# A change to a kernel

A Trainium2 kernel in raw Bass. Each change is traced through the code before it is run; then its result is given, and at the end why.

## The inputs

From the reference program:

~~~python
D_MODEL = 1024
BATCH = 1
SEQ = 256
DEPTH = 2
N_MIXERS = 2
N_POOL_GROUPS = 4
POOL_GROUP = D_MODEL // N_POOL_GROUPS
POOL_WINDOWS = (2, 4, 8, 16)
N_HEADS = 16
QK_NOPE = 64
QK_ROPE = 32
V_HEAD = 64
Q_LORA = D_MODEL // 4
KV_LORA = D_MODEL // 8
ROPE_THETA = 10000.0
D_FF = 11 * D_MODEL // 4
Q_BLOCK = 128
EPS = 1e-6
N_MOD = 9
N_POOL_LAYERS = (DEPTH + 1) // 2
N_MLA_LAYERS = DEPTH // 2
ATTN_SCALE = (QK_NOPE + QK_ROPE) ** -0.5
DEPTH_2 = 1
CONV_DIM = 512
CONV_WIDTH = 3
NSA_HEADS = 8
NSA_KV_GROUPS = 2
NSA_HPG = NSA_HEADS // NSA_KV_GROUPS
NSA_HEAD_DIM = 64
NSA_DIM = NSA_HEADS * NSA_HEAD_DIM
CMP_LEN = 32
CMP_STRIDE = 16
CMP_HIDDEN = 256
SLC_LEN = 64
SLC_TOPN = 8
SLC_FORCE_BONUS = 1e6
WINDOW = 512
NSA_QBLOCK = 64
GDN_HEADS = 4
GDN_HEAD_DIM = 128
GDN_DIM = GDN_HEADS * GDN_HEAD_DIM
GDN_CONV = 4
GDN_CHUNK = 64
N_BRANCH = 3
BRANCH_DIM = 512
D_IN = 3 * CONV_DIM + NSA_DIM + 6 * NSA_KV_GROUPS * NSA_HEAD_DIM + 3 * NSA_HEADS + 4 * GDN_DIM + 2 * GDN_HEADS
def setup_inputs(seed=0):
    out = dict(first_inputs(seed))
    for name, value in second_inputs(seed + 1).items():
        if name != "x":
            out[name + "_2"] = value
    return out
def setup_inputs(seed=0):
    import zlib
    import numpy as np
    out = dict(_drawn_inputs(seed))
    spreads = {}
    factors = {'pool_b': 3.349,
     'mla_q_norm': 4.126,
     'norm_mix_2': 5.455,
     'nsa_qk_gain_2': 57.127,
     'cmp_pe_2': 64.0,
     'gdn_a_log_2': 3.159,
     'gdn_out_gain_2': 64.0,
     'b_gate_2': 24.499,
     'norm_ffn_2': 19.041,
     'b_router_group_2': 26.766,
     'b_router_expert_2': 57.524,
     'cmp_w1_2': 3.42,
     'cmp_w2_2': 3.11}
    for name, (base, spread) in spreads.items():
        noise = np.random.default_rng([zlib.crc32(name.encode()), seed]).standard_normal(out[name].shape)
        drawn = base * np.exp(spread * noise) if base else spread * noise
        out[name] = __import__('jax').numpy.asarray(drawn.astype(out[name].dtype))
    for name, factor in factors.items():
        out[name] = (out[name] * factor).astype(out[name].dtype)
    return out
~~~

## The kernel

This version passes the check below. Parts that the changes do not touch are left out, as marked.

~~~python
from contextlib import ExitStack
import concourse.bass as bass
from concourse import mybir
F32 = mybir.dt.float32
F32R = mybir.dt.float32r
ALU = mybir.AluOpType
ACT = mybir.ActivationFunctionType
AX = mybir.AxisListType
P = 128
S = 256
D = 1024
KT = D // P
TT = S // P
SLOT = KT * P
CHUNK = 3 * SLOT
# ... lines 16 to 34 left out
BASE = {}
# ... lines 36 to 39 left out
    BASE[_n] = _at
# ... lines 41 to 52 left out
NFILL = 76
def build(nc, stream, cols_d, ident_d, x_d, masks_d, gain_d, out_d):
    ctx = ExitStack()
    with ctx:
# ... lines 57 to 59 left out
        def sem(name):
            if name not in names:
                names[name] = ctx.enter_context(nc.semaphore(name))
            return names[name]
# ... lines 64 to 82 left out
        psA = ctx.enter_context(nc.psum_tensor("psA", [P, 4, 512], F32))
        psG = ctx.enter_context(nc.psum_tensor("psG", [P, 2, 512], F32))
        psS = ctx.enter_context(nc.psum_tensor("psS", [P, 2, 512], F32))
        ident, ones, before = cst[:, 0:P], cst[:, P:2 * P], cst[:, 2 * P:3 * P]
# ... lines 87 to 96 left out
        def chunk(n, a=0, b=CHUNK):
            return ring[:, n % RING, a:b]
# ... lines 99 to 141 left out
        def band(g, t):
# ... lines 143 to 147 left out
            return chunk(BASE["pool"], at, at + b - a), a, b
        HY = part(0, 4).rearrange("p (h k s) -> p h k s", h=2, k=KT)
        WS = [part(i, 2).rearrange("p (h n) -> p h n", h=2) for i in (4, 6, 8)]
        AP = part(22).rearrange("p (b h s) -> p b h s", b=2, h=2)
        chunk_used, h_ready, x_ready = sem("chunk_used"), sem("h_ready"), sem("x_ready")
        full = [sem(f"chunk_full{j}") for j in range(RING)]
        def arrived(eng, n, i=0):
            if isinstance(i, int):
                eng.wait_ge(full[(n + i) % RING], 16 * ((n + i) // RING + 1))
            else:
                eng.wait_ge(full[n % RING], i * 16 // RING + 16 * (n // RING + 1))
        def take_over(eng, stage):
            arrived(eng, BASE[stage] - 1 + RING)
# ... lines 161 to 169 left out
        def mixed_done(eng, m, t, d):
            if t == 0:
                eng.wait_ge(sem("y_half"), m + 1)
            elif d == 0:
                eng.wait_ge(sem("y_three"), m + 1)
            elif m == 1:
                eng.wait_ge(sem("pool_turn"), 1)
            elif m == 4:
                eng.wait_ge(chunk_used, BASE["mla"] + 7)
# ... lines 179 to 187 left out
        def _(sp):
# ... lines 189 to 195 left out
            for n in range(RING, 2 * RING):
                sp.wait_ge(chunk_used, n + 1 - RING)
# ... lines 198 to 202 left out
            with sp.Fori(2, BASE["moe"] // RING) as r:
                i = r * RING
                for j in range(RING):
                    sp.wait_ge(chunk_used, i + (j + 1 - RING))
                    sp.dma_start(ring[:, j, :], stream[bass.ds(i + j, 1), :, :].rearrange("o p n -> (o p) n")).then_inc(full[j], 16)
            for n in range(whole, BASE["out"] + 2 + RING):
                sp.wait_ge(chunk_used, n + 1 - RING)
# ... lines 210 to 220 left out
            def pair(r, p, final=False):
                free = c + 8 * (p - 1) + 1
                for j in range(8):
                    if j >= n_ring or not final:
                        sp.wait_ge(chunk_used, r * 48 + (free + j))
                    if j >= n_ring:
                        late(r, p, j - n_ring)
                    elif not final:
                        in_ring(r, c + n_ring * (p + 1) + j)
            sp.wait_ge(sem("hyb_acc"), 1)
            for i in range(LATE):
                late(0, 0, i)
            sp.wait_ge(chunk_used, c)
# ... lines 234 to 239 left out
            pair(0, 15, final=True)
# ... lines 241 to 304 left out
        def merged(m, n=1):
            if m < 4:
                return blk(18)[:, m * S:(m + n) * S]
            return H[:, m - 4:m - 4 + n, :].rearrange("p t s -> p (t s)")
# ... lines 309 to 319 left out
        def chunk_ends(s):
            return s == NFILL - 1 or ((s + 1) % 3 == 2 if s <= 40 else (s - 41) % 3 == 2)
# ... lines 322 to 330 left out
        EVAC, _n = {}, {"u_dve": 0, "u_act": 0}
        for _s in range(NFILL):
            _k = kind(_s)[0]
            _e = "u_dve" if _k == "branch" or (_k == "in" and (_s in GDN_TILE or 20 <= _s < 32)) else "u_act"
            if _e == "u_dve" or _k == "gate" or _s % 2 == 1:
                _n[_e] += 1
                EVAC[_s] = _e, _n[_e]
# ... lines 338 to 364 left out
        def _(pe):
            def mm(out, lhsT, rhs, start, stop):
                return nc.tensor.matmul(out, lhsT, rhs, start=start, stop=stop, skip_group_check=True)
# ... lines 368 to 389 left out
            def first_ada(j):
                if j == 5:
                    pe.wait_ge(sem("mod_in"), 16)
                else:
                    arrived(pe, j)
                if j < 4:
                    for k in (2 * j, 2 * j + 1):
                        for i in range(3):
                            a = (3 * (k % 2) + i) * 512
                            last = row(psA[32 * i:32 * i + 32, 0, :], k, chunk(j, a, a + 512), k == 0, k == KT - 1)
                else:
                    for q, k in enumerate(range(6) if j == 4 else (6, 7)):
                        for i in range(2):
                            a, at = (2 * q + i) * S, 32 * (2 * (k % 2) + i)
                            last = row(psA[at:at + 32, 1, 0:S], k, chunk(j, a, a + S), k < 2, k >= KT - 2)
                last.then_inc(sem("mod_sum") if j == 5 else chunk_used, 1)
            def rest_ada():
                arrived(pe, 5)
                for q in range(2):
                    for i in range(4):
                        a = SLOT + (2 * i + q) * S
                        last = row(psA[32 * i:32 * i + 32, 2, 0:S], 2 * i + q, chunk(5, a, a + S), q == 0, q == 1)
                last.then_inc(chunk_used, 1)
# ... lines 413 to 457 left out
            def out_product(c, src, name):
                for k in range(KT - 2):
                    cc, a = c + k // 3, k % 3 * SLOT
                    arrived(pe, cc)
                    for t in range(TT):
                        for d in range(2):
                            last = mm(psA[:, 2 * t + d, :], src(k)[:, t * P:(t + 1) * P],
                                      chunk(cc, a + d * 512, a + d * 512 + 512), start=(k == 0), stop=False)
                    if k % 3 == 2:
                        last.then_inc(chunk_used, 1)
                arrived(pe, c + 2)
                for t in range(TT):
                    for d in range(2):
                        for k in (KT - 2, KT - 1):
                            a = k % 3 * SLOT + d * 512
                            last = mm(psA[:, 2 * t + d, :], src(k)[:, t * P:(t + 1) * P],
                                      chunk(c + 2, a, a + 512), start=False, stop=(k == KT - 1))
                        if t + d == 1:
                            last.then_inc(sem("y_three" if t else "y_half"), 1)
                last.then_inc(sem(name), 1)
            def ffn(t0, nf, layer, na=0, g0=0):
# ... lines 479 to 493 left out
                def down_bank(f, tok, d, first=False, final=False):
                    t = t0 + f
                    for g, h in ((1, 0), (0, 1), (0, 0)):
                        last = mm(psA[:, 2 * tok + d, :], AP[:, t % 2, h, tok * P:(tok + 1) * P],
                                  WD[t % 3][:, g, d * 512:(d + 1) * 512],
                                  start=(first and g == 1), stop=final and g == h == 0)
                    return last
                def down(i, f, first=False):
# ... lines 502 to 504 left out
                    for tok in range(TT):
                        for d in range(2):
                            last = down_bank(f, tok, d, first)
                    last.then_inc(sem("down_done"), 1)
                def last_downs():
# ... lines 510 to 518 left out
                    down_bank(nf - 1, 0, 0, final=True)
                    down_bank(nf - 1, 0, 1, final=True).then_inc(sem("y_half"), 1)
                    down_bank(nf - 1, 1, 0, final=True).then_inc(sem("y_three"), 1)
                    down_bank(nf - 2, 1, 1).then_inc(sem("down_done"), 1)
                    down_bank(nf - 1, 1, 1, final=True).then_inc(sem("down_done"), 1)
# ... lines 524 to 572 left out
                down(0, 0, first=True)
# ... lines 574 to 598 left out
            def pool():
                c = BASE["pool"]
                arrived(pe, c)
                def mapped(g):
                    for k in range(2):
                        pe.wait_ge(sem("h_ve" if g >= 2 else "h_ac"), 2 * (g % 2) + k + 1)
                        a = (2 * g + k) * S
                        for u in range(TT):
                            last = mm(psG[:, g % 2, u * S:(u + 1) * S], H[:, 2 * g + k, u * P:(u + 1) * P],
                                      chunk(c, a, a + S), start=(k == 0 and u == 0), stop=(k == 1))
# ... lines 609 to 617 left out
                def token_major(g, t):
# ... lines 619 to 622 left out
                    if g == 3:
                        last.then_inc(sem("pool_turn" if t else "y_half"), 1)
                    elif g == 1 and t == 1:
                        last.then_inc(sem("y_three"), 1)
# ... lines 627 to 641 left out
                pe.sem_inc(chunk_used, 1)
                token_major(3, 0)
                token_major(3, 1)
            def mla():
                c = BASE["mla"]
                take_over(pe, "mla")
                def latent(m):
                    cc, s = c + m // 3, m % 3
                    arrived(pe, cc)
                    for k in range(KT):
# ... lines 652 to 654 left out
                        last = mm(out, chunk(cc, s * SLOT + k * P, s * SLOT + k * P + P),
                                  H[:, k, :], start=(k == 0), stop=(k == KT - 1))
                    last.then_inc(sem("mla_lat"), 1)
                def query(j):
                    out = psG[:, j, :] if j < 2 else psS[:, 0, :]
                    for e in range(2):
                        h = 2 * j + e
                        cc, a = c + 2 + h // 12, (h % 12) * 256
                        arrived(pe, cc)
                        for k in range(2):
                            last = mm(out[:, e * S:(e + 1) * S], chunk(cc, a + k * P, a + k * P + P), CQN[:, k, :],
                                      start=(e == 0 and k == 0), stop=(k == 1))
                    last.then_inc(sem("mla_qps"), 1)
                def keys(b):
                    for i in range(2):
                        a = SLOT + (2 * b + i) * P
                        last = mm(psA[:, b, i * S:(i + 1) * S], chunk(c + 1, a, a + P), CQN[:, 2, :],
                                  start=(i == 0), stop=True)
                    last.then_inc(sem("mla_kv"), 1)
                def values(i):
# ... lines 675 to 678 left out
                    mm(psS[:, half_, :], CQN[:, 2, t * P:(t + 1) * P], chunk(c + 1, a, a + 512),
# ... lines 680 to 720 left out
                arrived(pe, c + 3)
                pe.wait_ge(sem("mla_sq"), 2)
                mm(psG[:, 0, 0:S], chunk(c + 3, SLOT + 1024, SLOT + 1024 + P), KR, start=True,
# ... lines 724 to 726 left out
                pe.sem_inc(chunk_used, 1)
# ... lines 728 to 744 left out
                for u in range(HEADS):
                    j = (u + 3) // 2
                    if u % 2 == 1 and j < HEADS // 2:
                        pe.wait_ge(sem("mla_kvout"), 8)
                        pe.wait_ge(sem("mla_q"), j)
                        if j in (2, 6):
                            pe.sem_inc(chunk_used, 1)
# ... lines 752 to 759 left out
                pe.sem_inc(chunk_used, 1)
                out_product(c + 4, lambda k: MO[:, k, :], "chunk_used")
            def hybrid():
# ... lines 763 to 770 left out
                def evacuated(s):
                    pe.wait_ge(sem(EVAC[s][0]), EVAC[s][1])
                def fill(s):
# ... lines 774 to 776 left out
                    if 4 <= s < 48 and s % 2 == 0:
                        evacuated(s - 3)
                        if s - 4 in EVAC:
                            evacuated(s - 4)
                    elif 48 <= s < 73:
                        evacuated(45 if s == 48 else s - 1)
                    elif s == 73:
                        pe.wait_ge(sem("branch_lo"), 9)
                    elif s >= 74:
                        evacuated(s - 2)
                    w = WS[s % 3]
# ... lines 788 to 797 left out
                    else:
                        for terms in (((1, 0), (0, 1)), ((0, 0),)):
                            for k in range(KT):
                                for g, h in terms:
                                    last = mm(psG[:, bank, a:a + S], w[:, g, k * P:(k + 1) * P], HY[:, h, k, :],
                                              start=(a == 0 and k == 0 and g == 1),
                                              stop=(g == h == 0 and k == KT - 1))
                    last.then_inc(sem("slot_done"), 1)
                    if s == 1:
                        after("gdn_act", GA, "gt")
                    if chunk_ends(s):
                        pe.sem_inc(chunk_used, 1)
# ... lines 810 to 818 left out
                arrived(pe, c)
                pe.wait_ge(sem("slot_lo"), 1)
                bank, a, n = slot_bank(0)
                def small(k):
                    pe.wait_ge(sem("h_step"), KT * NORMED[6] + (k - 3 if k >= 4 else k + 5))
                    return mm(psS[0:32, 0, 0:S], chunk(c, k * 32, k * 32 + 32), H[:, k, :],
                              start=(k == 4), stop=(k == 3))
                for k in range(KT):
                    pe.wait_ge(sem("hy_hi"), k + 1)
                    for g in (1, 0):
                        mm(psG[:, bank, a:a + S], WS[0][:, g, k * P:(k + 1) * P], HY[:, 0, k, :],
# ... lines 830 to 835 left out
                for k in range(KT):
                    pe.wait_ge(sem("hy_lo"), k + 1)
                    last = mm(psG[:, bank, a:a + S], WS[0][:, 0, k * P:(k + 1) * P], HY[:, 1, k, :],
                              start=False, stop=(k == KT - 1))
                last.then_inc(sem("slot_done"), 1)
# ... lines 841 to 952 left out
                cc = BASE["cmp"]
                after("nsa_dve", SD, "bl")
                after("gdn_act", GA, "nroot")
                for y in range(2):
                    for l in range(16):
                        s, j = y * 4 + l // 4, l % 4
                        q, a = cc + s // 3, (s % 3) * SLOT + j * S
                        if j == 0:
                            arrived(pe, q)
                        last = mm(psS[32 * j:32 * j + 32, y, 0:S], BL[y][:, l, :, :].rearrange("p g c -> p (g c)"),
                                  chunk(q, a, a + S), start=(l < 4), stop=(l >= 12))
# ... lines 964 to 986 left out
                arrived(pe, cc + 2)
                for g in range(2):
                    for k in range(2):
                        a = w2 + (k * 2 + g) * P
                        mm(psS[:, 0, g * NCMP:(g + 1) * NCMP], chunk(cc + 2, a, a + P), HID[:, 0, k, g, :],
                           start=(k == 0), stop=(k == 1))
                for g in range(2):
                    for k in range(2):
                        a = w2 + (4 + k * 2 + g) * P
                        last = mm(psS[0:NCMP, 1, g * P:(g + 1) * P], HID[:, 1, k, g, :], chunk(cc + 2, a, a + P),
# ... lines 997 to 1004 left out
                pe.sem_inc(chunk_used, 3)
# ... lines 1006 to 1063 left out
                            for j, o in enumerate((S, 0, P)):
                                last = nc.tensor.transpose(psS[:, g, j * P:(j + 1) * P],
                                                           NPB[p % 2][:, a + o:a + o + P], ident)
                    last.then_inc(sem("nsa_tr"), 1)
                def product(p):
                    t, y = PAIRS[p]
                    pe.wait_ge(sem("nsa_pt"), p + 1)
                    if p == 0:
                        evacuated(47)
                    elif y == 0:
                        pe.wait_ge(sem("branch_lo"), 5 + t)
                    src = NPTB[p % 2]
                    if y == 0:
                        for g in range(2):
                            last = mm(psG[64 * g:64 * g + 64, 1, 0:S], VGC[:, g, 64 * g:64 * g + 64],
                                      src[0:NCMP, 384 * g:384 * g + S], start=True, stop=False)
                    else:
                        for kt, (o, w) in enumerate(((0, S), (P, P))):
                            for g in range(2):
                                a = 384 * g + S * kt
                                last = mm(psG[64 * g:64 * g + 64, 1, o:S], VG[:, y - 1, kt, 64 * g:64 * g + 64],
                                          src[:, a:a + w], start=False, stop=(y == 2 and kt == 1))
                    last.then_inc(sem("nsa_pv"), 1)
                after("nsa_dve", SD, "ready")
                scores(0)
                scores(1)
                fill(47)
                for p in range(11):
                    fill(48 + 2 * p)
                    turn(p)
                    if p + 2 < 12:
                        scores(p + 2)
                    fill(49 + 2 * p)
                    product(p)
                turn(11)
                fill(70)
                product(11)
# ... lines 1101 to 1108 stand in the diff
                    pe.wait_ge(sem("h_ve" if k >= 4 else "h_ac"), 10)
                    a, r = 2 * SLOT + k * 36, 64 * (k % 2)
                    last = mm(psS[r:r + 36, 0, 0:S], chunk(c, a, a + 36), H[:, k, :], start=(k < 2), stop=(k >= KT - 2))
                last.then_inc(chunk_used, 1)
                idle(4, P)
                pe.wait_ge(sem("rt_lgx"), 1)
                pe.wait_ge(sem("rt_lgy"), 1)
                for t in range(TT):
                    out = psS[:, 0, S + t * 36:S + (t + 1) * 36]
                    last = mm(out, LGX[0:100, t * P:(t + 1) * P], FO[0:100, :], start=True, stop=True)
                last.then_inc(sem("rt_lgt"), 1)
                idle(26, P)
                pe.wait_ge(sem("rt_asg"), 1)
                mm(psS[:, 1, 0:E], before, ASG[:, 0, :], start=True, stop=True)
                mm(psS[:, 1, E:2 * E], before, ASG[:, 1, :], start=False, stop=False)
                mm(psS[:, 1, E:2 * E], ones, ASG[:, 0, :], start=False, stop=True).then_inc(sem("rt_cnt"), 1)
                idle(4, P)
                gather_half(0, 0, 0)
                pe.wait_ge(sem("rt_max1"), 1)
                nc.tensor.transpose(psS[0:1, 0, 0:P], blk(22)[:, 128:129], ident).then_inc(sem("rt_max1t"), 1)
                gather_half(0, 0, 1)
            def gather_half(r, p, b):
                if b == 0:
                    pe.wait_ge(sem("sp_sel"), r * 6 + (p + 1))
                for k in range(4 * b, 4 * b + 4):
                    for t in range(TT):
                        last = mm(psG[:, b, (k % 4) * P:(k % 4 + 1) * P], HTOK[:, t, k * P:(k + 1) * P],
                                  SEL[:, p % 2, t, :], start=(k % 4 == 0 and t == 0), stop=(t == 1))
                last.then_inc(sem("sp_ga"), 1)
            def half(c, g, a=0, n=512):
                a += (g % 6) * 512
                return chunk(c + g // 6, a, a + n)
            def pair_half(r, p, g, a=0, n=512):
                if g < 48 - 6 * LATE:
                    return half(BASE["moe"] + (8 - LATE) * p, g, a, n)
                a += (g % 6) * 512
                return blk(LATE_AT[(g - 48 + 6 * LATE) // 6], 3)[:, a:a + n]
            def half_arrived(r, p, g):
                if g < 48 - 6 * LATE:
                    arrived(pe, BASE["moe"] + (8 - LATE) * p + g // 6, r * (6 * (8 - LATE)))
                else:
                    pe.wait_ge(sem(f"late_{g // 6 - 8 + LATE}"), r * (6 * 16) + 16 * (p + 1))
            def half_used(ins):
                ins.then_inc(chunk_used, 1)
            def sparse():
# ... lines 1154 to 1197 left out
                def scatter(r, p, final=False):
                    pe.wait_ge(sem("sp_ys"), r * 12 + 2 * (p + 1))
                    first = isinstance(r, int) and p == 0
                    for t in range(TT):
                        for d in range(2):
                            for h in (1, 0):
                                last = mm(psA[:, 2 * t + d, :], SELT[:, p % 2, t * P:(t + 1) * P],
                                          YS[:, h, d * 512:(d + 1) * 512], start=(first and h == 1),
                                          stop=(final and h == 0))
                            if final:
# ... lines 1208 to 1227 left out
                scatter(0, NP - 1, final=True)
            def dense():
# ... lines 1230 to 1244 left out
                def step(r, p):
# ... lines 1246 to 1258 left out
                    pe.sem_inc(chunk_used, 5)
                    for h in range(2):
                        for f in range(FE):
                            for e in range(2):
# ... lines 1263 to 1265 left out
                                first = isinstance(r, int) and p == 0 and e == f == 0
                                for t in range(TT):
                                    last = mm(psA[:, 2 * t + h, :], HD[:, e * FE + f, t * P:(t + 1) * P],
                                              pair_half(r, p, g), start=first, stop=(e == 1 and f == FE - 1))
# ... lines 1270 to 1278 left out
                pe.wait_ge(chunk_used, BASE["moe"] + 8 * NP)
                pe.sem_inc(sem("moe_acc"), 4)
            pe.sem_inc(sem("down_done"), 1)
# ... lines 1282 to 1319 left out
        def _(ac):
# ... lines 1321 to 1324 left out
            def weight_parts(i, j, c, t, f):
                arrived(ac, c, j)
                if f >= 2:
                    ac.wait_ge(sem("down_done"), i + (t - 1))
                A(WG[f % 2][:, 0, :], chunk(c, 0, 2 * SLOT), ACT.Copy).then_inc(sem("hi_gu"), 1)
                A(WD[t % 3][:, 0, :], chunk(c, 2 * SLOT, CHUNK), ACT.Copy).then_inc(sem("hi_dn"), 1)
            def high_gate_up(layer, f=0):
                c = BASE[f"ffn{layer}"] + f
                arrived(ac, c)
                A(WG[f][:, 0, :], chunk(c, 0, 2 * SLOT), ACT.Copy).then_inc(sem("hi_gu"), 1)
            def high_down(layer, f=0):
# ... lines 1336 to 1338 left out
                A(WD[t % 3][:, 0, :], chunk(BASE[f"ffn{layer}"] + f, 2 * SLOT, CHUNK), ACT.Copy)\
                    .then_inc(sem("hi_dn"), 1)
            def high_slot(s):
                c, a = slot_at(s)
                arrived(ac, c)
                A(WS[s % 3][:, 0, :], chunk(c, a, a + SLOT), ACT.Copy).then_inc(sem("slot_hi"), 1)
            def high_first(u):
                c, a = BASE["ffn0"], u * SLOT
                arrived(ac, c)
                A(WG[0][:, 0, a:a + SLOT], chunk(c, a, a + SLOT), ACT.Copy).then_inc(sem("hi_first"), 1)
# ... lines 1349 to 1361 left out
            def first_norm():
# ... lines 1363 to 1370 left out
                ac.wait_ge(chunk_used, 4)
# ... lines 1372 to 1382 left out
                ac.sem_inc(sem("hi_gu"), 1)
# ... lines 1384 to 1386 left out
                ac.wait_ge(chunk_used, 6)
                A(ADRN, psA[:, 2, 0:S], ACT.Copy).then_inc(sem("ada_row"), 1)
            def passage(n, layer=None):
# ... lines 1390 to 1409 left out
                for k in range(KT if n not in (1, 4) else 4):
# ... lines 1411 to 1413 left out
                    if n == 6:
                        A(by_tok(HY[:, 0, k, :]), feature(k), ACT.Copy, scale=scale(k)).then_inc(sem("hy_hi"), 1)
# ... lines 1416 to 1531 left out
            def hybrid():
# ... lines 1533 to 1544 left out
                def tick(s):
                    what, r, m = kind(s)
                    ac.wait_ge(sem("slot_done"), s + 1)
                    if what == "gate" and s >= 48:
                        gate(s)
                    if s + 3 < NFILL:
                        high_slot(s + 3)
                    if s in (5, 11):
                        dst, src = UK[:, s // 3 - 1:s // 3 + 1, :], pair(s)
                        A(dst[0:64], src[0:64], ACT.Copy)
                        A(dst[64:P, :, 0:S - 1], src[64:P, :, 1:S], ACT.Copy).then_inc(sem("u_act"), 1)
                    elif s in (17, 19):
                        A(UZ[:, s - 17:s - 15, :], pair(s), ACT.Silu).then_inc(sem("u_act"), 1)
                    elif s in (33, 35):
                        A(UQ[:, s - 33:s - 31, :], pair(s), ACT.Copy).then_inc(sem("u_act"), 1)
                    elif s in (37, 39):
                        A(UKV[:, s - 37:s - 35, :], pair(s), ACT.Copy).then_inc(sem("u_act"), 1)
                    elif what == "gate" and s < 48 and s % 2 == 1:
                        gate(s - 1)
                        gate(s)
                    elif s in (24, 26, 30, 32):
                        t = (24, 26, 30, 32).index(s)
                        ac.wait_ge(sem("ya_ready"), t + 1)
                        A(BM[0][0][:, t, :], CY, ACT.Copy).then_inc(sem("branch_hi"), 1)
                def sigmoids(r, s):
                    ac.wait_ge(sem("u_act"), EVAC[s][1])
# ... lines 1571 to 1587 left out
                ac.wait_ge(*[sem("u_dve"), EVAC[3][1]])
# ... lines 1589 to 1604 left out
                ac.wait_ge(sem("u_dve"), EVAC[9][1])
# ... lines 1606 to 1613 left out
                ac.wait_ge(sem("u_dve"), EVAC[15][1])
# ... lines 1615 to 1634 left out
                ac.wait_ge(sem("u_act"), EVAC[35][1])
# ... lines 1636 to 1649 left out
                ac.wait_ge(sem("u_act"), EVAC[39][1])
# ... lines 1651 to 1667 left out
                def soft(p):
                    t, y = PAIRS[p]
                    ac.wait_ge(sem("nsa_max"), p + 1)
                    for g in range(2):
                        for i in range(TT):
                            a, w = (i * NCMP, NCMP) if y == 0 else ((0, S) if i else (S, P))
                            x = NPB[p % 2][:, 384 * g + a:384 * g + a + w]
                            last = A(x, x, ACT.Exp, bias=NM[p % 2][:, 2 * g + i:2 * g + i + 1],
                                     accum_out=SM[p % 2][:, 2 * g + i:2 * g + i + 1])
                    last.then_inc(sem("nsa_exp"), 1)
                def copy(p):
                    t, y = PAIRS[p]
                    ac.wait_ge(sem("nsa_tr"), p + 1)
                    if p >= 2:
                        ac.wait_ge(sem("nsa_pv"), p - 1)
                    rows, w = (NCMP, S) if y == 0 else (P, 384)
                    A(NPTB[p % 2][0:rows, 0:768].rearrange("p (g s) -> p g s", g=2)[:, :, 0:w],
                      psS[0:rows, 0:2, 0:w], ACT.Copy).then_inc(sem("nsa_pt"), 1)
                def outcome(t):
                    ac.wait_ge(sem("nsa_pv"), 3 * t + 3)
                    A(BM[1][0][:, t, :], psG[:, 1, 0:S], ACT.Copy).then_inc(sem("branch_hi"), 1)
                soft(0)
                tick(47)
                sigmoids(0, 47)
                for p in range(11):
                    tick(48 + 2 * p)
                    copy(p)
                    soft(p + 1)
                    tick(49 + 2 * p)
                    if 49 + 2 * p == 59:
                        sigmoids(2, 59)
                    if p % 3 == 2:
                        outcome(p // 3)
                copy(11)
                tick(70)
                outcome(3)
                nc.scalar.dma_start(blk(21), gain_d).then_inc(sem("gain_in"), 16)
# ... lines 1705 to 1710 stand in the diff
                A(ROUTE[0:1, 1000:1001], eps[0:1, 0:1], ACT.Exp)
                ac.wait_ge(sem("rt_max"), 1)
                A(EX, EX, ACT.Exp).then_inc(sem("rt_exp"), 1)
            def sparse():
                def selected(r, p):
                    ac.wait_ge(sem("sp_st"), r * 2 + (p + 1))
                    A(SELT[:, p % 2, :], psS[:, 1, 0:S], ACT.Copy)
                    for e in range(2):
                        q = slice(64 * e, 64 * e + 64)
                        last = A(GSL[q, p % 2:p % 2 + 1], psS[q, 1, S + e:S + e + 1], ACT.Copy)
                    last.then_inc(sem("sp_stout"), 1)
                def outcome(r, p, h):
                    if h == 0:
                        ac.wait_ge(sem("sp_stout"), r * 2 + (p + 1))
                    if h == 0:
                        ac.wait_ge(sem("sp_dn"), r * 2 + (p + 1))
                    else:
                        ac.wait_ge(chunk_used, r * 16 + (BASE["moe"] + 8 * (p + 1)))
                    A(YS[:, 0, h * 512:(h + 1) * 512], psG[:, h, :], ACT.Copy, scale=GSL[:, p % 2:p % 2 + 1])\
                        .then_inc(sem("sp_yh"), 1)
                def step(r, p):
                    ac.wait_ge(sem("sp_gu"), r * 2 + (p + 1))
                    A(HSIL, psS[:, 0, :], ACT.Silu).then_inc(sem("sp_si"), 1)
                    ac.wait_ge(sem("sp_ht"), r * 2 + (p + 1))
                    A(HT.rearrange("p f s -> p (f s)"), psS[:, 0, :], ACT.Copy).then_inc(sem("sp_htout"), 1)
                    if not isinstance(r, int) or p < NP - 1:
                        selected(r, p + 1)
                    outcome(r, p, 0)
                    outcome(r, p, 1)
                selected(0, 0)
                step(0, 0)
                step(0, 1)
                with ac.Fori(0, NP // 2 - 2) as r:
                    for j in range(2):
                        step(r, 2 + j)
                step(0, NP - 2)
                step(0, NP - 1)
# ... lines 1748 to 1784 left out
        def _(ve):
# ... lines 1786 to 1788 left out
            def ada(g0, c, j, g=0):
                arrived(ve, c, g * (2 * RING))
# ... lines 1791 to 1793 left out
                w = chunk(c).rearrange("p (k m n) -> p k m n", k=per, m=n)
# ... lines 1795 to 1804 left out
                ve.sem_inc(chunk_used, 1)
            def weight_parts(i, c, t, f):
                ve.wait_ge(sem("hi_gu"), i + (t + 1))
                V.tensor_tensor(WG[f % 2][:, 1, :], chunk(c, 0, 2 * SLOT), WG[f % 2][:, 0, :],
                                ALU.subtract).then_inc(sem("lo_gu"), 1)
                ve.wait_ge(sem("hi_dn"), i + (t + 1))
                V.tensor_tensor(WD[t % 3][:, 1, :], chunk(c, 2 * SLOT, CHUNK), WD[t % 3][:, 0, :],
                                ALU.subtract).then_inc(sem("lo_dn"), 1)
                ve.wait_ge(sem("lo_gu"), i + (t + 1))
                ve.wait_ge(sem("lo_dn"), i + (t + 1))
                ve.sem_inc(chunk_used, 1)
# ... lines 1816 to 1827 left out
            def mod_sums(layer, a, n, count):
# ... lines 1829 to 1833 left out
                ve.sem_inc(sem("mod_made"), 1)
# ... lines 1835 to 1839 left out
            def low_gate_up(layer, f=0):
                t = NF * layer + f
                ve.wait_ge(sem("hi_gu"), t + 1)
                V.tensor_tensor(WG[f][:, 1, :], chunk(BASE[f"ffn{layer}"] + f, 0, 2 * SLOT), WG[f][:, 0, :],
                                ALU.subtract).then_inc(sem("lo_gu"), 1)
            def low_down(layer, f=0):
                t = NF * layer + f
                ve.wait_ge(sem("hi_dn"), t + 1)
                V.tensor_tensor(WD[t % 3][:, 1, :], chunk(BASE[f"ffn{layer}"] + f, 2 * SLOT, CHUNK), WD[t % 3][:, 0, :],
                                ALU.subtract).then_inc(sem("lo_dn"), 1)
            def parts_made(layer, f=0):
                ve.wait_ge(sem("lo_gu"), NF * layer + f + 1)
                ve.wait_ge(sem("lo_dn"), NF * layer + f + 1)
                ve.sem_inc(chunk_used, 1)
            def low_slot(s):
                c, a = slot_at(s)
                ve.wait_ge(sem("slot_hi"), s + 1)
                V.tensor_tensor(WS[s % 3][:, 1, :], chunk(c, a, a + SLOT), WS[s % 3][:, 0, :],
                                ALU.subtract).then_inc(sem("slot_lo"), 1)
            def low_first():
                ve.wait_ge(sem("hi_first"), 1)
                V.tensor_tensor(WG[0][:, 1, 0:SLOT], chunk(BASE["ffn0"], 0, SLOT), WG[0][:, 0, 0:SLOT],
                                ALU.subtract).then_inc(sem("lo_first"), 1)
            def low_second():
                c = BASE["ffn0"]
                ve.wait_ge(sem("hi_gu"), 1)
                V.tensor_tensor(WG[0][:, 1, SLOT:2 * SLOT], chunk(c, SLOT, 2 * SLOT), WG[0][:, 0, SLOT:2 * SLOT],
                                ALU.subtract).then_inc(sem("lo_gu"), 1)
# ... lines 1868 to 1871 left out
                ve.wait_ge(chunk_used, 6)
# ... lines 1873 to 1908 left out
            def lows(k, hi, lo, done):
                ve.wait_ge(sem(hi[0]), hi[1] + k + 1)
                ve.wait_ge(sem("h_step"), done)
                V.tensor_tensor(lo[:, 1, k, :], H[:, k, :], lo[:, 0, k, :], ALU.subtract)\
# ... lines 1913 to 1940 left out
            def passage(n, layer=None, released=None):
# ... lines 1942 to 1948 left out
                else:
                    ve.wait_ge(sem("y_half"), 7)
                    V.tensor_tensor(both(X[:, 0, :]), both(X[:, 0, :]), psA[:, 0:2, :], ALU.add).then_inc(x_ready, 1)
                    ve.wait_ge(sem("y_three"), 7)
                    link(V.tensor_tensor(X[:, 1, 0:512], X[:, 1, 0:512], psA[:, 2, :], ALU.add))
                    ve.wait_ge(sem("hyb_acc"), 1)
# ... lines 1955 to 1971 left out
                split, pair = (("hy_hi", 0, "hy_lo"), HY) if n == 6 else (("h_hi", 8 * layer, "h_lo"), HP)
# ... lines 1973 to 1990 left out
            def ffn(c0, t0, nf, na=0, g0=0, ahead=None, sums=None):
# ... lines 1992 to 1995 left out
                def low(i, f):
                    ve.wait_ge(sem("hidden_hi"), i + (t0 + f + 1))
                    V.tensor_tensor(AP[:, f % 2, 1, :], act[:, f % 2, :], AP[:, f % 2, 0, :],
                                    ALU.subtract).then_inc(sem("act_ready"), 1)
# ... lines 2000 to 2044 left out
            def sparse():
# ... lines 2046 to 2048 left out
                def low(r, p):
                    for h in range(2):
                        ve.wait_ge(sem("sp_yh"), r * 4 + (2 * p + h + 1))
                        V.scalar_tensor_tensor(YS[:, 1, h * 512:(h + 1) * 512], psG[:, h, :], GSL[:, p % 2:p % 2 + 1],
                                               YS[:, 0, h * 512:(h + 1) * 512], ALU.mult, ALU.subtract)\
# ... lines 2054 to 2084 left out
            def pool():
# ... lines 2086 to 2089 left out
                ve.wait_ge(chunk_used, BASE["pool"] + 1)
# ... lines 2091 to 2094 left out
            def mla():
# ... lines 2096 to 2100 left out
                arrived(ve, c + 3)
                both = chunk(c + 3, SLOT, SLOT + 512)
                cos = chunk(c + 3, SLOT + 512, SLOT + 512 + S)
                sin = chunk(c + 3, SLOT + 512 + S, SLOT + 512 + 2 * S)
# ... lines 2105 to 2140 left out
            def hybrid():
# ... lines 2142 to 2150 left out
                def evac(s, ins):
                    ins.then_inc(sem("u_dve"), 1)
                    ve.wait_ge(sem("u_dve"), EVAC[s][1])
# ... lines 2154 to 2165 left out
                def conv_low(t):
                    ve.wait_ge(sem("branch_hi"), t + 1)
                    link(V.tensor_tensor(BM[0][1][:, t, :], CY, BM[0][0][:, t, :], ALU.subtract), "branch_lo")
# ... lines 2169 to 2176 left out
                def short_conv(s):
# ... lines 2178 to 2185 left out
                    else:
                        ins = V.tensor_tensor(CY, CC, x, ALU.mult)
                        evac(s, ins)
                        ve.sem_inc(sem("ya_ready"), 1)
                def merge(s):
                    what, r, b = kind(s)
                    ve.wait_ge(sem("gate_act"), {0: 0, 2: 2, 1: 4}[r] + 1 + b // 2)
                    if r == 0:
                        evac(s, V.tensor_tensor(merged(2 * b, 2), gate_tile(r, 2 * b, 2), slot_out(s), ALU.mult))
                    else:
                        t = (act, sg)[s % 2][:, :, :].rearrange("p a s -> p (a s)")
                        link(V.tensor_tensor(t, gate_tile(r, 2 * b, 2), slot_out(s), ALU.mult))
                        evac(s, V.tensor_tensor(merged(2 * b, 2), merged(2 * b, 2), t, ALU.add))
# ... lines 2199 to 2202 left out
                def tick(s):
                    ve.wait_ge(sem("slot_done"), s + 1)
                    if s in (25, 27, 31, 33):
                        conv_low((25, 27, 31, 33).index(s))
                    if s in GDN_TILE and s % 2 == 1:
                        taps(s - 1)
                        taps(s)
                    elif s in (25, 27):
                        short_conv(s - 1)
                        if s == 27:
                            short_conv(s)
                        for y in range(2):
                            transposed((s - 19) // 2, y)
                        conv_taps((s - 20) // 3)
                        if s == 25:
                            short_conv(s)
                    elif 20 <= s < 32 and s % 2 == 1:
                        short_conv(s - 1)
                        short_conv(s)
                    elif kind(s)[0] == "branch":
                        merge(s)
                    if s + 3 < NFILL:
                        low_slot(s + 3)
                def taken(s):
                    ve.wait_ge(sem("slot_done"), s + 1)
# ... lines 2228 to 2251 left out
                for u in range(NU):
                    h, n = divmod(u, 2)
                    V.scalar_tensor_tensor(DEC[:, u, :], row[:, u, :], unit_col(GC, h, n),
                                           MK[:, M_BIG:M_BIG + P], ALU.subtract, ALU.add)
                rl = RL.rearrange("p (n h) -> p h n", n=2)
                link(V.tensor_copy(rl, row[:, :, P - 1:P].rearrange("p (h n) o -> p h (n o)", n=2)))
                g_step("diff", V.tensor_tensor(GX, RL, GC, ALU.subtract))
# ... lines 2259 to 2269 left out
                ve.wait_ge(sem("u_act"), EVAC[11][1])
# ... lines 2271 to 2306 left out
                V.tensor_tensor(TM, idb, TM, ALU.subtract)
                V.tensor_tensor(TMT, idb, TMT, ALU.subtract).then_inc(sem("gdn_t"), 1)
# ... lines 2309 to 2311 left out
                for lev in range(1, 7):
# ... lines 2313 to 2316 left out
                    for y in range(2):
                        ve.wait_ge(sem("gdn_r"), 4 * lev - 3 + y)
                        V.tensor_tensor(TM[:, 4 * y:4 * y + 4, :], TM[:, 4 * y:4 * y + 4, :],
                                        psA[:, 2 + y, :].rearrange("p (u s) -> p u s", u=4),
                                        ALU.subtract).then_inc(sem("gdn_t"), 1)
# ... lines 2322 to 2331 left out
                g_step("vn", V.tensor_tensor(VNEW, UU[:, 1:NU:2, :], psA[:, 2, :].rearrange("p (h s) -> p h s", h=GH),
                                             ALU.subtract))
# ... lines 2334 to 2359 left out
                V.tensor_tensor(BM[2][1], YG, BM[2][0], ALU.subtract).then_inc(sem("branch_lo"), 1)
# ... lines 2361 to 2382 left out
                        else:
                            V.tensor_reduce(top[:, 2 * g + 1:2 * g + 2], x[:, 0:S], AX.X, ALU.max)
                            last = V.tensor_reduce(top[:, 2 * g:2 * g + 1], x[:, S:384], AX.X, ALU.max)
                    link(last)
                    link(V.tensor_scalar(NM[p % 2], top, -1.0, None, ALU.mult), "nsa_max")
                def scaled(p):
                    t, y = PAIRS[p]
                    ve.wait_ge(sem("nsa_exp"), p + 1)
                    f = FC[p % 2]
                    link(V.reciprocal(f, SM[p % 2]))
                    gate = GATE[:, :, y * 8 + t:y * 8 + t + 5:4].rearrange("p i g -> p g i")
                    f3 = f.rearrange("p (g i) -> p g i", g=2)
                    link(V.tensor_tensor(f3, f3, gate, ALU.mult))
                    for g in range(2):
                        for i in range(TT):
                            a, w = (i * NCMP, NCMP) if y == 0 else ((0, S) if i else (S, P))
                            x = NPB[p % 2][:, 384 * g + a:384 * g + a + w]
                            last = V.tensor_scalar(x, x, f[:, 2 * g + i:2 * g + i + 1], None, ALU.mult)
                    link(last, "nsa_p")
                def outcome_low(t):
                    ve.wait_ge(sem("branch_hi"), 6 + t)
                    V.tensor_tensor(BM[1][1][:, t, :], psG[:, 1, 0:S], BM[1][0][:, t, :], ALU.subtract)\
                        .then_inc(sem("branch_lo"), 1)
                largest(0)
                tick(46)
                tick(47)
                scaled(0)
                for p in range(11):
                    s = 48 + 2 * p
                    taken(s)
                    largest(p + 1)
                    low_slot(s + 3)
                    if p and p % 3 == 0:
                        outcome_low(p // 3 - 1)
                    taken(s + 1)
                    scaled(p + 1)
# ... lines 2419 to 2427 stand in the diff
                for i in range(4):
                    V.memset(ROUTE[:, 576 + i:577 + i], float(4 - i))
                V.memset(LGX[32:64], 0.0)
                link(V.tensor_tensor(FO, ident[:, 0:36], ident[:, 64:100], ALU.add))
            def router():
                w = ROUTE
                G3 = w[:, 0:64].rearrange("p (t e) -> p t e", t=2)
                LE = w[:, 128:192].rearrange("p (t e) -> p t e", t=2)
                EXL = w[:, 256:264].rearrange("p (t e) -> p t e", t=2)
                D2 = w[:, 264:266].rearrange("p (t o) -> p t o", t=2)
                OH = w[:, 336:344].rearrange("p (t e) -> p t e", t=2)
                T1 = w[:, 384:448].rearrange("p (t e) -> p t e", t=2)
                O1 = w[:, 448:512].rearrange("p (t e) -> p t e", t=2)
                O2 = w[:, 512:576].rearrange("p (t e) -> p t e", t=2)
                W4 = w[:, 576:580]
                W32 = w[:, 584:616]
                Z = w[:, 640:656].rearrange("p (i t o) -> p i t o", i=8, t=2)
                ve.wait_ge(chunk_used, BASE["out"] + 3)
                link(V.tensor_scalar(LGX[0:36], psS[0:36, 0, 0:S], col("b_rt", 0)[0:36], None, ALU.add), "rt_lgx")
                ve.wait_ge(sem("rt_lgt"), 1)
                lg = psS[:, 0, S:S + 72].rearrange("p (t c) -> p t c", t=2)
                def first_max(src, weights, out, best, n):
                    link(V.tensor_reduce(Z[:, best], src, AX.X, ALU.max))
                    link(V.tensor_tensor(out, src, Z[:, best].to_broadcast([P, 2, n]), ALU.is_equal))
                    link(V.tensor_tensor(out, out, weights[:, None, :].to_broadcast([P, 2, n]), ALU.mult))
                    link(V.tensor_reduce(Z[:, 7], out, AX.X, ALU.max))
                    link(V.tensor_tensor(out, out, Z[:, 7].to_broadcast([P, 2, n]), ALU.is_equal))
                first_max(lg[:, :, 0:4], W4, OH, 0, 4)
                link(V.tensor_scalar(OH, OH, 1.0, 1e30, ALU.subtract, ALU.mult))
                for t in range(TT):
                    last = V.tensor_tensor(LE[:, t, :].rearrange("p (g e) -> p g e", g=4),
                                           lg[:, t, 4:36].rearrange("p (g e) -> p g e", g=4),
                                           OH[:, t, :][:, :, None].to_broadcast([P, 4, 8]), ALU.add)
                link(last)
                first_max(LE, W32, O1, 1, 32)
                link(V.scalar_tensor_tensor(T1, O1, -4e30, LE, ALU.mult, ALU.add))
                first_max(T1, W32, O2, 4, 32)
                link(V.tensor_tensor(ASG, O1, O2, ALU.add), "rt_asg")
                V.tensor_tensor(EXL, lg[:, :, 0:4], Z[:, 0].to_broadcast([P, 2, 4]), ALU.subtract)
                link(V.tensor_tensor(D2, Z[:, 4], Z[:, 1], ALU.subtract), "rt_max")
# ... lines 2468 to 2493 left out
            ve.sem_inc(x_ready, 2)
# ... lines 2495 to 2507 left out
            def first_parts_made():
                ve.wait_ge(chunk_used, BASE["mla"] + 7)
# ... lines 2510 to 2559 left out
def _pack_stream(a):
# ... lines 2561 to 2577 left out
    first = np.concatenate([a["ada_w"][0][:, 12 * P:16 * P].reshape(KT, P, 4 * P).transpose(1, 0, 2).reshape(P, -1),
                            a["ada_w"][0][:, 16 * P:18 * P].reshape(KT, P, 2 * P).transpose(1, 0, 2).reshape(P, -1)], axis=1)
    out[4:6] = first.reshape(P, 2, CHUNK).transpose(1, 0, 2)
# ... lines 2581 to 2733 left out
~~~

## The check

Each version is built for the chip and then run in the instruction-level simulator with its race detector on. The run must end, and the outputs must be finite and agree with the reference within bounds. A version can fail by a data race, a semaphore race, a deadlock, NaN or inf, wrong values, a read of memory that it has not written, or a refusal by the build. The simulator fills memory that was never written with NaN and refuses most reads of bytes that still belong to an earlier tile.

## Change 1, to the kernel above

~~~diff
--- before.py
+++ after.py
@@ -1101,8 +1101,30 @@
                 fill(71)
                 for s in range(72, NFILL):
                     fill(s)
-                evacuated(NFILL - 1)
-                out_product(BASE["out"], merged, "hyb_acc")
+                def out_bank(k, t, d, first=False, final=False):
+                    for g, h in ((1, 0), (0, 1), (0, 0)):
+                        last = mm(psA[:, 2 * t + d, :], HY[:, h, k, t * P:(t + 1) * P],
+                                  WS[(k + 1) % 3][:, g, d * 512:(d + 1) * 512],
+                                  start=(first and g == 1), stop=(final and g == h == 0))
+                    return last
+                for k in range(KT - 2):
+                    pe.wait_ge(sem("mg_lo"), k // 2 + 1)
+                    pe.wait_ge(sem("wo_lo"), k + 1)
+                    if k in (2, 5):
+                        pe.sem_inc(chunk_used, 1)
+                    for t in range(TT):
+                        for d in range(2):
+                            last = out_bank(k, t, d, first=(k == 0))
+                    last.then_inc(sem("out_k"), 1)
+                pe.wait_ge(sem("mg_lo"), 4)
+                pe.wait_ge(sem("wo_lo"), KT)
+                for t in range(TT):
+                    for d in range(2):
+                        out_bank(KT - 2, t, d)
+                        last = out_bank(KT - 1, t, d, final=True)
+                        if t + d == 1:
+                            last.then_inc(sem("y_three" if t else "y_half"), 1)
+                last.then_inc(sem("hyb_acc"), 1)
             def router():
                 c = BASE["out"] + 2
                 for k in range(KT):
@@ -1705,6 +1727,24 @@
                 tick(71)
                 sigmoids(1, 71)
                 tick(72)
+                def high_merged(b):
+                    ac.wait_ge(sem("u_dve"), EVAC[72 + b][1])
+                    A(HY[:, 0, 2 * b:2 * b + 2, :].rearrange("p k s -> p (k s)"), merged(2 * b, 2), ACT.Copy)\
+                        .then_inc(sem("mg_hi"), 1)
+                def high_out(k):
+                    if k < 3:
+                        ac.wait_ge(sem("slot_done"), 74 + k)
+                    else:
+                        ac.wait_ge(sem("out_k"), k - 2)
+                    cc, a = BASE["out"] + k // 3, k % 3 * SLOT
+                    arrived(ac, cc)
+                    A(WS[(k + 1) % 3][:, 0, :], chunk(cc, a, a + SLOT), ACT.Copy).then_inc(sem("wo_hi"), 1)
+                for b in range(4):
+                    high_merged(b)
+                    if b < 3:
+                        high_out(b)
+                for k in range(3, KT):
+                    high_out(k)
             def router():
                 ac.wait_ge(chunk_used, BASE["out"] + 3)
                 A(LGX[64:100], psS[64:100, 0, 0:S], ACT.Copy).then_inc(sem("rt_lgy"), 1)
@@ -2419,9 +2459,32 @@
                     low_slot(s + 4)
                 tick(70)
                 outcome_low(3)
-                for s in range(71, NFILL):
+                def low_merged(b):
+                    ve.wait_ge(sem("mg_hi"), b + 1)
+                    V.tensor_tensor(HY[:, 1, 2 * b:2 * b + 2, :].rearrange("p k s -> p (k s)"), merged(2 * b, 2),
+                                    HY[:, 0, 2 * b:2 * b + 2, :].rearrange("p k s -> p (k s)"), ALU.subtract)\
+                        .then_inc(sem("mg_lo"), 1)
+                def low_out(k):
+                    ve.wait_ge(sem("wo_hi"), k + 1)
+                    cc, a = BASE["out"] + k // 3, k % 3 * SLOT
+                    V.tensor_tensor(WS[(k + 1) % 3][:, 1, :], chunk(cc, a, a + SLOT), WS[(k + 1) % 3][:, 0, :],
+                                    ALU.subtract).then_inc(sem("wo_lo"), 1)
+                for s in range(71, 74):
                     tick(s)
+                low_merged(0)
+                low_out(0)
+                tick(74)
+                low_merged(1)
+                low_out(1)
+                tick(75)
+                low_merged(2)
+                low_merged(3)
+                low_out(2)
+                low_out(3)
+                low_out(4)
                 orders()
+                for k in range(5, KT):
+                    low_out(k)
             def orders():
                 for i in range(32):
                     V.memset(ROUTE[:, 584 + i:585 + i], float(32 - i))
~~~

### Trace

1. Hunks in order.
- PE: `evacuated(NFILL - 1)` and `out_product(BASE["out"], merged, "hyb_acc")` go. Instead, split products read `HY` and `WS[(k + 1) % 3]` into psA banks 0-3, with waits on `mg_lo` and `wo_lo`, increments of `out_k`, `chunk_used`, `y_half`, `y_three`, `hyb_acc`.
- ACT: `high_merged(b)` writes HY high parts (`mg_hi`); `high_out(k)` writes WS high parts (`wo_hi`).
- DVE: `low_merged` and `low_out` write the low parts (`mg_lo`, `wo_lo`); `orders()` moves between `low_out(4)` and `low_out(5)`.

2. Shapes. `WS` is `part(i, 2)` viewed with h=2, so 1024 columns each, equal to SLOT = 8·128. The copied slice `a:a + SLOT` for k = 5 is chunk out+1, a = 2048 to 3072 = CHUNK. For k = 7 it is chunk out+2, 1024 to 2048, which leaves the router weights at `2 * SLOT + k * 36` alone. `merged(2 * b, 2)` gives 512 columns for b = 0..3 (m = 0, 2 in blk 18; 4, 6 in H), matching `HY[:, 0, 2*b:2*b+2, :]`. ACT reads SBUF and writes SBUF; DVE likewise. All operands are legal.

3. Can WS be overwritten while a fill still reads it? Fills 73, 74, 75 use WS[1], WS[2], WS[0]. `high_out(0)` writes WS[1] after slot_done 74, which is fill 73. `high_out(1)` writes WS[2] after 75, fill 74. `high_out(2)` writes WS[0] after 76, fill 75. For k = 3 the buffer is WS[1], last read by product 0, and `out_k` >= 1 covers it. k = 5 waits 3, covering product 2; k = 7 waits 5, covering product 4. `low_out(k)` follows `wo_hi` k+1 and so inherits the same order. The Trainium skill's TensorE page says matmuls complete in program order, so each count covers its predecessors. Closed.

4. Can HY be overwritten under a reader? Gate and input fills read HY, and the slot sequence puts branch work in 72..75 (`EVAC[72 + b]` must be u_dve for the merges). `high_merged(0)` waits for the merge of 72, which waited slot_done 73; every earlier fill has completed by then. Branch fills use other operands on lines left out. The merges wait on `gate_act` for `sigmoids(1, 71)`, consistent with gates ending at 71. Closed on the printed lines.

5. Are the merged values final when copied? `evac` attaches u_dve to the last addition and DVE waits for it, so `low_merged` has its own producer landed as well as `mg_hi`. ACT waits the exact count. PE at k = 0, 1 waits mg_lo 1, at k = 2, 3 it waits 2, at k = 4, 5 it waits 3, then 4 for k = 6, 7. Each covers tiles 2b and 2b+1.

6. Deadlock walk.
- DVE tick(73) waits slot_done 74 and merges. low_merged(0) needs mg_hi 1: ACT has EVAC[72] already. low_out(0) needs wo_hi 1: slot_done 74 and the stream chunk.
- tick(74) needs fill 74, which needs evacuated(72). low_merged(1) needs mg_hi 2 (EVAC[73], done); low_out(1) needs slot_done 75.
- tick(75) needs fill 75, which needs evacuated(73). ACT's order is merged 2, out 2, merged 3: EVAC[74], slot_done 76, EVAC[75], none waiting on a later DVE step.
- low_out(3) needs high_out(3), hence out_k 1, hence mg_lo 1 and wo_lo 1. low_out(4) needs out_k 2, hence wo_lo 2.
- high_out(5) needs out_k 3, hence mg_lo 2 and wo_lo 3, given before. high_out(7) needs out_k 5, hence mg_lo 3 and wo_lo 5. The last pair needs wo_lo 8. No cycle appears.

7. `chunk_used` counts. The old product raised it at k = 2 and k = 5; the new one does so at the same k, and the router adds the third, giving BASE["out"]+3. At k = 2, wo_lo 3 proves DVE finished slots 0..2, and each followed ACT's copy. At k = 5, wo_lo 6 does this for chunk out+1. Matmuls read no ring bytes here, so the sequencer-only `sem_inc` carries no unfinished PE read. It is not being used as completion of a matmul. Refill is ordered.

8. PE no longer calls `arrived` on out+2, yet the router reads that chunk. Is this ordered? wo_lo 8 follows wo_hi 8, which follows ACT's `arrived(ac, out + 2)` on the full DMA count. The chain closes it.

9. psA start and banks. `first and g == 1` opens each of four banks once, at k = 0. The later terms accumulate; the final term per bank is (0, 0) at k = 7. Bits clear per bank, so no bank disturbs another. y_half fires after bank 1, which follows bank 0; y_three after bank 2; hyb_acc after bank 3. DVE reads only announced banks. Earlier users of psA are passed before PE reaches fill 72: the score turns waited on DVE and ACT through p = 11.

10. The removed `evacuated(NFILL - 1)` protected merged data and psG bank reuse. mg_lo 4 comes after tick(75) and its evac, so by the last pair, hence by hyb_acc, that merge has completed. Router and late loads are still behind it.

11. `orders()` writes ROUTE, LGX[32:64] and FO while WS and HY are now alive; previously both were dead by then. Do they share bytes? Their definitions are in the omitted lines, so this is undecided. The same holds for passage 7's scratch after y_half, while banks 2 and 3 still read HY and WS. Late loads wait for hyb_acc, which now covers the last HY/WS reads.

12. Numerics: terms (lo W × hi x), (hi W × lo x), (hi × hi) drop only lo × lo, the form the fills use. The five new semaphores are small against the 256 on the core, of which some are reserved.

13. Weighing: every printed dependency closes. The riskiest new access is the rewriting of WS by `high_out`, closed by `ac.wait_ge(sem("out_k"), k - 2)` and slot_done 74 + k. The remaining doubt is an unseen alias under `orders()` or the passage. The forecast is a pass.

Verdict before the run: it passes the check (chance of passing: 75 in 100).

### Result

The version passed the check. It also gave the right result on a Trainium2 chip.

## Why change 1 passed

A near version failed with a semaphore race:

~~~text
SemaphoreRace: DVE (I-14894) increments semaphore 100:chunk_used from 173 to 174 and is not ordered after SP (I-149)'s wait for it >= 173, which can be met by PE (I-7511) (incremented it to 173) and also by this update: on hardware the wait may pass after either.
~~~

From that version to this one:

~~~diff
--- before.py
+++ after.py
@@ -1111,4 +1111,6 @@
                     pe.wait_ge(sem("mg_lo"), k // 2 + 1)
                     pe.wait_ge(sem("wo_lo"), k + 1)
+                    if k in (2, 5):
+                        pe.sem_inc(chunk_used, 1)
                     for t in range(TT):
                         for d in range(2):
@@ -2468,7 +2470,4 @@
                     V.tensor_tensor(WS[(k + 1) % 3][:, 1, :], chunk(cc, a, a + SLOT), WS[(k + 1) % 3][:, 0, :],
                                     ALU.subtract).then_inc(sem("wo_lo"), 1)
-                    if k in (2, 5):
-                        ve.wait_ge(sem("wo_lo"), k + 1)
-                        ve.sem_inc(chunk_used, 1)
                 for s in range(71, 74):
                     tick(s)
~~~

The place most easily broken is the handover of the first two ring chunks from `BASE["out"]` on. PE no longer reads them (its router still reads the third); ACT and DVE do, while SP waits for successive values of `chunk_used`. PE still raises that semaphore just before, through `if chunk_ends(s): pe.sem_inc(chunk_used, 1)`, which fires at `s == NFILL - 1`.

The near version raised it from DVE, in `low_out` at k = 2 and 5. DVE reaches `low_out(2)` after `tick(75)`, on `slot_done` 76. That increment rides on fill 75's last matmul, whereas PE's `sem_inc` comes after it. Nothing orders DVE's increment behind PE's or behind SP's wait. The message says so: SP's wait for 173 can be met by PE's update or by DVE's. The pair is likely PE's last fill increment and DVE's at k = 2, since the BASE values are not printed.

Here `if k in (2, 5): pe.sem_inc(chunk_used, 1)` keeps these updates on PE, in program order after the fills' and before the router's. It stands behind `pe.wait_ge(sem("wo_lo"), k + 1)`, whose 3 and 6 prove that both readers of the chunk, ACT and then DVE, have finished. So each value means what SP takes it to mean. The rule comes from the message: no other unordered update may be able to meet the wait in place of the one it counts.

The trace in hindsight. Step 7 decided it in part: it shows that values 3 and 6 of `wo_lo` cover ACT's and DVE's reads, so the refill is safe. It does not ask which engine raises `chunk_used` or whether another engine's update could meet SP's wait, which is the fault of the near version. Step 2 on the size of `part`, step 4 on the operands of the branch fills and step 9 on the earlier psA users rest partly on left-out lines. The result settles step 11's doubt for this run: no alias of `orders()` or the last passage with HY or WS did harm, in the simulator or on the chip.

To carry over. When the release of a ring chunk moves because other engines now read it, check both that the releasing engine has waited for every reader and that its increment is ordered after the neighbouring increments of the same semaphore that a wait counts, or after that wait.
